# A change to a kernel

A Trainium2 kernel in raw Bass. Each change is traced through the code before it is run; then its result is given, and at the end why.

## The inputs

From the reference program:

~~~python
D_MODEL = 1024
BATCH = 1
SEQ = 256
DEPTH = 2
DEC_BATCH = 8
DEC_SEQ = 1
PAST_LEN = 1024
PAGE_SIZE = 128
N_A_LAYERS = DEPTH // 2
N_B_LAYERS = DEPTH - N_A_LAYERS
CHUNK = 128
D_A = D_MODEL
A_GROUPS = 8
A_GROUP_DIM = D_A // A_GROUPS
N_HEADS = 8
HEAD_DIM = D_MODEL // (2 * N_HEADS)
V_DIM = 2 * HEAD_DIM
ROT_DIM = HEAD_DIM // 4
ROPE_THETA = 500000.0
Q_BLOCK = 128
N_EXPERTS = 16
N_EXPERT_GROUPS = 4
EXPERTS_PER_GROUP = N_EXPERTS // N_EXPERT_GROUPS
TOP_K = 2
D_EXPERT = 512
DEEPNORM_ALPHA = (2 * DEPTH) ** 0.25
DEEPNORM_BETA = (8 * DEPTH) ** -0.25
LN_EPS = 1e-5
kernel_name = 'yoco_gmlp_diffattn_moe_step'
~~~

The reference program's inputs, by name, type and shape:

~~~text
x_prompt: float32 [1, 256, 1024]
x_sample: float32 [8, 1, 1024]
cache_k: float32 [80, 128, 8, 2, 64]
cache_v: float32 [80, 128, 8, 128]
page_table: int32 [8, 8]
c_prompt: float32 [1, 1024]
c_sample: float32 [8, 1024]
ada_w: float32 [2, 1024, 6144]
ada_b: float32 [2, 6144]
ln_g: float32 [2, 2, 1024]
ln_b: float32 [2, 2, 1024]
a_w_in: float32 [1, 1024, 2048]
a_ln_g: float32 [1, 1024]
a_ln_b: float32 [1, 1024]
a_w_s: float32 [1, 8, 128, 128]
a_b_s: float32 [1, 8, 128]
a_w_out: float32 [1, 1024, 1024]
kv_w_k: float32 [1024, 1024]
kv_w_v: float32 [1024, 1024]
b_w_q: float32 [1, 1024, 1024]
b_lam_q1: float32 [1, 64]
b_lam_k1: float32 [1, 64]
b_lam_q2: float32 [1, 64]
b_lam_k2: float32 [1, 64]
b_subln_g: float32 [1, 128]
b_w_o: float32 [1, 1024, 1024]
router_w: float32 [1024, 16]
router_bias: float32 [16]
moe_w_gate: float32 [2, 16, 1024, 512]
moe_w_up: float32 [2, 16, 1024, 512]
moe_w_down: float32 [2, 16, 512, 1024]
~~~

## The kernel

This version passes the check below. Parts that the changes do not touch are left out, as marked.

~~~python
import math
from contextlib import ExitStack, contextmanager
import numpy as np
import concourse.bass as bass
from concourse import mybir
F32 = mybir.dt.float32
F32R = mybir.dt.float32r
I32 = mybir.dt.int32
ALU = mybir.AluOpType
ACT = mybir.ActivationFunctionType
AX = mybir.AxisListType
P = 128
D = 1024
C = D // P
TP = 256
NB = 8
T = TP + NB
DEPTH = 2
NE = 16
EG = 4
FE = 512
FB = FE // P
H = 8
HD = 64
PAST = 1024
PAGE = 128
NPG = PAST // PAGE
POOLN = 80
ROT = HD // 4
ALPHA = (2 * DEPTH) ** 0.25
EPS = 1e-5
LAM_INIT = 0.8 - 0.6 * math.exp(-0.3 * 1)
NEG = -1e30
SLOTS = 6
TILE = 4096
NBANK = 4
TOP = 2
SLOT_N = TOP * T
SPAN = P
PACK = SLOT_N + SPAN
NK = -(-SLOT_N // P)
LAST = SLOT_N - (NK - 1) * P
NR = 1 + NB
PAIRS = ((2, 0), (1, 3), (4, 5))
LOADS = [("k", 0), ("k", 1)] + [x for m in range(NB - 2) for x in (("k", m + 2), ("v", m))] + [("v", NB - 2), ("v", NB - 1)]
K_ID, K_ROT, K_ONE, K_TRI, K_MASK, K_IOTA, K_PART = 0, 128, 256, 384, 512, 768, 768 + T
K_N = 768 + T + 5
V_LNG, V_LNB, V_AG, V_AB, V_SUB, V_N = 0, 32, 64, 72, 80, 81
# ... lines 49 to 77 left out
def cache_slot(kind, seq, k):
    j = LOADS.index((kind, seq))
    return PAIRS[j % 3][k], 4 * (j // 3 + 1)
class Tally:
    def __init__(self, sem):
        self.sem, self.n, self.turn = sem, 0, None
    def add(self, k=1):
        self.n += k
        return self.value()
    def value(self, back=0):
        v = self.n - back
        return v if self.turn is None else self.turn + v
@contextmanager
def turns(eng, count, per):
    before = {t: t.n for t in per}
    with eng.Fori(0, count) as i:
        for t, k in per.items():
            t.turn = i * k
        yield i
    for t, k in per.items():
        assert t.n - before[t] == k, (t.sem, t.n - before[t], k)
        t.turn = None
        t.n = before[t] + k * count
def build(nc, a, o):
    with ExitStack() as ctx:
        place = {}
        def sb(name, shape, dt=F32):
            place[name] = -(-nc.sbuf_base // 32) * 32
            return ctx.enter_context(nc.sbuf_tensor(name, shape, dt))
        def rounded(name, of, first, n):
            return nc.alloc_sbuf_tensor_at(name, [P, n], F32R, offset=place[of] + 4 * first)[:, :]
        def sem(name):
            return ctx.enter_context(nc.semaphore(name))
        wring = sb("wring", [P, SLOTS, TILE])
        kst = sb("kst", [P, K_N])
        xT = sb("xT", [P, C, T])
        hT = sb("hT", [P, C, T])
        yT = sb("yT", [P, C, T])
        reg1 = sb("reg1", [P, C * PACK])
        reg2 = sb("reg2", [P, C * PACK])
# ... lines 118 to 120 left out
        tokB = sb("tokB", [P, 2, D])
        ws2 = sb("ws2", [P, 16, P])
# ... lines 123 to 130 left out
        mT = sb("mT", [P, 48, NR])
# ... lines 132 to 157 left out
        abT = reg1[:, 0:2 * C * T].rearrange("p (c t) -> p c t", t=T)
        crows = reg1[:, 2 * C * T:C * PACK]
        cqT = reg2[:, 0:C * T].rearrange("p (c t) -> p c t", t=T)
# ... lines 161 to 175 left out
        xlo = rounded("xlo", "tok4", D, D).rearrange("p (c n) -> p c n", n=P)
        whi = [rounded(f"whi{q}", of, first, 2048).rearrange("p (k n) -> p k n", n=512)
               for q, (of, first) in enumerate((("ws2", 0), ("hT", 0), ("tok4", 2 * D), ("yT", 0)))]
        wlo = rounded("wlo", "wring", 0, SLOTS * TILE).rearrange("p (s n) -> p s n", s=SLOTS)
        def quarter(ring, q, slot):
            return ring[:, slot, (q % 2) * 2048:(q % 2 + 1) * 2048].rearrange("p (k n) -> p k n", n=512)
        cos, sin = flatB[:, 0:T], flatB[:, T:2 * T]
# ... lines 183 to 194 left out
        uT = abT[:, 0:C, :]
# ... lines 196 to 202 left out
        def mrow(l, n):
            if l == 1 and 6 <= n <= 8:
                return flatB[0:NR, NB * (NPG + 1) * 16:NB * (NPG + 1) * 16 + 512]
            rows = mrows if l == 0 and n < 10 else qtok
            return rows[0:NR, (n % 2) * 512:(n % 2 + 1) * 512]
        def before(l, n):
            if (l, n) in ((1, 7), (1, 8)):
                return l, n - 1
            return (l, n - 2) if n >= 2 else (l - 1, n + 10)
        pj = [ctx.enter_context(nc.psum_tensor(f"pj{i}", [P, 512], F32)) for i in range(NBANK)]
        tb = [ctx.enter_context(nc.psum_tensor(f"tb{i}", [P, 512], F32)) for i in range(2)]
        gu = [ctx.enter_context(nc.psum_tensor(f"gu{i}", [P, 512], F32)) for i in range(2)]
# ... lines 215 to 217 left out
        slot_in = [sem(f"slot{i}_in") for i in range(SLOTS)]
# ... lines 219 to 222 left out
        pj_done, pj_evac = sem("pj_done"), sem("pj_evac")
        tb_done, tb_evac = sem("tb_done"), sem("tb_evac")
        st_done = sem("st_done")
        dve_own = sem("dve_own")
        op_ready = sem("op_ready")
        act_in = sem("act_in")
        act_out = sem("act_out")
        sq_ready = sem("sq_ready")
        hi_ready = sem("hi_ready")
        lo_ready = sem("lo_ready")
        part_used = sem("part_used")
        xhi_ready = sem("xhi_ready")
# ... lines 235 to 243 left out
        at = {}
        block = ctx.enter_context(nc.Block())
        @block.tensor
        def _(pe):
# ... lines 248 to 251 left out
            uses = at["uses"] = []
            def loaded(s, k=1, turn=0):
                loads[s] += 16 * k
                pe.wait_ge(slot_in[s], turn + loads[s])
            def operand():
                pe.wait_ge(op_ready, op.add())
            def squares():
                pe.wait_ge(sq_ready, sqn.add())
            def group(rows, n, pairs):
                k = banks[0]
                banks[0] += 1
                if k >= NBANK:
                    pe.wait_ge(pj_evac, g.value(NBANK - 1))
                out = pj[k % NBANK][0:rows, 0:n]
                for j, (lhsT, rhs) in enumerate(pairs):
                    m = pe.matmul(out, lhsT, rhs, start=(j == 0), stop=(j == len(pairs) - 1))
                m.then_inc(pj_done, 1)
                g.add()
            def turned(rows, src):
                k = banks[0] % NBANK
                banks[0] += 1
                pe.wait_ge(pj_evac, g.value(NBANK - 1))
                for c in range(4):
                    m = pe.transpose(pj[k][0:rows, c * P:(c + 1) * P], src[:, c, :], ident)
                m.then_inc(pj_done, 1)
                g.add()
            def small(parts):
                if b.n >= 2:
                    pe.wait_ge(tb_evac, b.value(1))
                bank = tb[b.n % 2]
                for (rows, c0, n), fn in parts:
                    m = fn(bank[0:rows, c0:c0 + n])
                m.then_inc(tb_done, 1)
                b.add()
            def emptied():
                pe.wait_ge(tb_evac, b.value())
            def tr(src, rows=P):
                return lambda dst: pe.transpose(dst, src, ident[0:rows, 0:rows])
            def mm(lhsT, rhs, start=True, stop=True):
                return lambda dst: pe.matmul(dst, lhsT, rhs, start=start, stop=stop)
            def project(s, src, turn=0):
                loaded(s, turn=turn)
                w = wring[:, s, :].rearrange("p (k n) -> p k n", n=512)
                for f in range(4):
                    group(P, T, [(w[:, k, f * P:(f + 1) * P], src[:, k, :]) for k in range(C)])
                uses.append((s, g.n))
            def stat(src, which):
                for k in range(C):
                    m = pe.matmul(st[which][:, :], kst[:, K_ONE:K_ONE + P], src[:, k, :],
                                  start=(k == 0), stop=(k == C - 1))
                m.then_inc(st_done, 1)
                sd.add()
            def norm(src, beside=lambda: None):
                stat(src, 0)
                beside()
                squares()
                stat(sqT, 1)
            def to_tokens(src):
                for q in range(2):
                    small([((NB, c * P, P), tr(src[:, 4 * q + c, TP:T])) for c in range(4)])
                for j in range(2):
                    for q in range(2):
                        small([((P, c * P, P), tr(src[:, 4 * q + c, j * P:(j + 1) * P])) for c in range(4)])
            row_group = {}
            def ada_tile(l, n, s, count=None):
                if count is None:
                    loaded(s)
                else:
                    pe.wait_ge(slot_in[s], count)
                w = wring[:, s, :].rearrange("p (k n) -> p k n", n=512)
                group(NR, 512, [(cT[:, k, :], w[:, k, :]) for k in range(C)])
                row_group[l, n] = g.n
                uses.append((s, g.n))
            def ada_turn(l, n):
                pe.wait_ge(pj_evac, row_group[l, n])
                small([((P, 16 * c, NR), tr(mrow(l, n)[:, c * P:(c + 1) * P], NR)) for c in range(4)])
                at[f"turn{l}_{n}"] = b.n
# ... lines 329 to 347 left out
            for q in range(2):
                small([((P, c * P, P), tr(ws[:, 4 * q + c, :])) for c in range(4)])
            ada_tile(0, 4, 4)
            operand()
            for s in (5, 0, 1, 2):
                project(s, hT)
            at["uv"] = g.n
            ada_turn(0, 4)
            pe.wait_ge(pj_evac, g.n)
# ... lines 357 to 365 left out
                       for i in range(2) for j in range(2)])
            ada_turn(0, 6)
            ada_tile(0, 7, 5)
            operand()
            for s in (0, 1):
                project(s, uT)
            at["a_out"] = g.n
            ada_turn(0, 7)
            ada_tile(0, 8, 2)
            operand()
            def beside():
                ada_turn(0, 8)
                ada_tile(0, 9, 3)
# ... lines 379 to 425 left out
                def part(q, slot):
                    pe.wait_ge(lo_ready, lo.add())
                    hi, low = whi[q], quarter(wlo, q, slot)
                    for k in range(4):
                        c = 4 * (q % 2) + k
                        for n, (x, w) in enumerate(((xhi, hi), (xhi, low), (xlo, hi))):
                            m = pe.matmul(gu[q // 2][:, :], x[:, c, :], w[:, k, :],
                                          start=(c == 0 and n == 0), stop=(c == C - 1 and n == 2))
                    m.then_inc(part_used, 1)
                    used.add()
# ... lines 436 to 450 left out
                def step(s, behind=True, turn=0):
                    pe.wait_ge(xe_ready, xn.add())
                    for q in range(4):
                        part(q, s + q // 2)
                    loads[s] += 16
                    loads[s + 1] += 16
                    if behind:
                        down(s + 2, turn)
                    pe.wait_ge(a_ready, an.add())
                    small([((P, f * P, P), tr(atok[:, f * P:(f + 1) * P])) for f in range(FB)])
# ... lines 461 to 487 left out
            def more_pe(l):
# ... lines 489 to 491 left out
                with pe.If(many):
                    x, p_, ev = Tally(m["x"]), Tally(m["piece"]), Tally(m["evac"])
                    ev.add()
                    with turns(pe, NE, {x: 2, p_: 32 * 24, ev: 24}):
                        for half in range(2):
                            pe.wait_ge(m["x"], x.add())
                            for rnd in range(12):
# ... lines 499 to 508 left out
                                i.then_inc(m["done"], 1)
                                pe.wait_ge(m["evac"], ev.add())
                with pe.Else():
                    pe.nop()
# ... lines 513 to 515 left out
            operand()
            def beside():
                ada_turn(1, 2)
                ada_tile(1, 3, 3)
            norm(yT, beside)
            ada_turn(1, 3)
            ada_tile(1, 4, 4)
            operand()
            for s in (5, 2, 0, 1):
                project(s, xT)
            at["kv"] = g.n
            ada_turn(1, 4)
            operand()
            for s in (3, 4):
                project(s, hT)
            at["q"] = g.n
            for src, ready in ((uT, at["kv"]), (cqT, at["q"])):
                pe.wait_ge(pj_evac, ready)
                for h in range(H):
                    small([((P, 0, T), mm(kst[:, K_ROT:K_ROT + P], src[:, h, :]))])
# ... lines 536 to 556 left out
            def spread(s):
                for n in range(2):
                    group(P, 512, [(ident[0:NB, s:s + 1].to_broadcast([NB, P]), qtok[0:NB, n * 512:(n + 1) * 512])])
                at[f"spread{s}"] = g.n
# ... lines 561 to 630 left out
            squares()
            small([((P, 0, H * NB), mm(kst[:, K_ONE:K_ONE + P], sqT[:, :, TP:T]))])
            at["rms_sample"] = b.n
            operand()
            for s in (3, 4):
                project(s, hT)
            at["b_out"] = g.n
            ada_tile(1, 10, 5)
            operand()
# ... lines 640 to 648 left out
        def _(sp):
            free = [None] * SLOTS
            done = [0]
            def slot(s, n=512):
                return wring[:, s, :].rearrange("p (k n) -> p k n", n=n)
            def load(s, src, groups=None, n=512):
                if free[s]:
                    sp.wait_ge(*free[s])
                sp.dma_start(slot(s, n), src).then_inc(slot_in[s], 16)
                if groups is None:
                    user, done[0] = at["uses"].pop(0)
                    assert user == s
                else:
                    done[0] += groups
                free[s] = (pj_done, done[0])
            def ada(l, n, s):
                load(s, columns("ada_w", n, l))
            def columns(name, n, l=None):
                w = a[name] if l is None else a[name][l]
                return w.rearrange("(k p) n -> p k n", p=P)[:, :, n * 512:(n + 1) * 512]
# ... lines 669 to 719 left out
                def parts(e, both):
                    return part_used, 4 * NE * l + 4 * e + (4 if both else 2)
                def result(e):
                    return pj_done, at[f"moe{l}"] + 2 * (e + 1)
                def step(s, e):
                    if e < NE:
                        load(s, gate[e], 0)
                        load(s + 1, up[e], 0)
                        free[s], free[s + 1] = parts(e, False), parts(e, True)
                    if e > 0:
                        load(s + 2, down[e - 1], 0, D)
                        free[s + 2] = result(e - 1)
# ... lines 732 to 763 left out
            def pages(cache, seq, k, s, sem_, value):
                with sp.Fori(0, 4) as i:
                    page = sp.value_load(ptab[0:1, bass.ds(seq * NPG + 4 * k + i, 1)], min_val=0, max_val=POOLN - 1)
                    sp.wait_ge(sem_, value)
                    sp.dma_start(wring[:, s, bass.ds(i * D, D)],
                                 cache[bass.ds(page, 1)].rearrange("a p n -> p (a n)")).then_inc(slot_in[s], 16)
            def used(kind, seq, k):
                if kind == "k":
                    return keys_used, 2 * seq + k + 1
                return (pj_done, at[f"values{seq}"]) if k else (values_used, seq + 1)
# ... lines 774 to 795 left out
        def _(pool):
# ... lines 797 to 815 left out
            def clear(l):
                pool.wait_ge(tb_evac, at[f"router{l}"])
                pool.memset(reg2[:], 0.0).then_inc(yg_clear, 1)
# ... lines 819 to 821 left out
            pool.wait_ge(tb_evac, at["k_tok"])
            pool.dma_start(o["k_prompt"][0].rearrange("(j p) h c d -> p j (h c d)", p=P), tokB[:]).then_inc(stored["kp"], 16)
            pool.dma_start(o["k_sample"].rearrange("b t h c d -> (b t) (h c d)"), ksm[0:NB, :]).then_inc(stored["ks"], 16)
            pool.wait_ge(tb_evac, at["v2_tok"])
# ... lines 826 to 829 left out
        def _(act):
            g, inp = Tally(pj_evac), Tally(act_in)
            banks = [0]
            def evac(dst, func=ACT.Copy, rows=P, n=T):
                bank = pj[banks[0] % NBANK]
                banks[0] += 1
                act.wait_ge(pj_done, g.add())
                act.activation(dst, bank[0:rows, 0:n] if n < 512 or rows < P else bank[:, :].rearrange("p (f n) -> p f n", n=P), func).then_inc(pj_evac, 1)
            def evac_wide(dst, rows):
                evac(dst if rows < P else dst.rearrange("p (f n) -> p f n", n=P), rows=rows, n=512)
            def answer(dst, src, func, **kw):
                act.wait_ge(act_in, inp.add())
                act.activation(dst, src, func, **kw).then_inc(act_out, 1)
            sd = Tally(st_done)
            def square(src):
                act.wait_ge(act_in, inp.add())
                act.activation(sqT[:], src, ACT.Square).then_inc(sq_ready, 1)
            def norm(src, beside=lambda: None):
                square(src)
                beside()
                act.wait_ge(st_done, sd.add(2))
                act.activation(rs[:], st[1][:, :], ACT.Sqrt, bias=epsc[:, 0:1], scale=1.0 / D).then_inc(act_out, 1)
            def rows(l, n):
                if l or n >= 2:
                    act.wait_ge(tb_done, at["turn%d_%d" % before(l, n)])
                evac(mrow(l, n), rows=NR, n=512)
            act.wait_ge(rows_in, 16 * 8)
            act.activation(crow, crow, ACT.Silu).then_inc(c_silu, 1)
            for n in range(5):
                rows(0, n)
            for f in range(2 * C):
                evac(abT[:, f, :], ACT.Gelu_apprx_tanh)
            act.wait_ge(pool_own, 1)
            norm(zT, lambda: rows(0, 5))
            rows(0, 6)
            rows(0, 7)
            for f in range(C):
                evac(yT[:, f, :])
            rows(0, 8)
            norm(yT[:], lambda: rows(0, 9))
            rows(0, 10)
            def moe(l):
# ... lines 872 to 882 left out
                slots = list(at[f"moe{l}_loads"])
                def high(q, s, turn=0, first=False):
                    s += q // 2
                    if q % 2 == 0:
                        slots[s] += 16
                        act.wait_ge(slot_in[s], turn + slots[s])
                    if not first:
                        act.wait_ge(part_used, used.add())
                    act.activation(whi[q], quarter(wring, q, s), ACT.Copy).then_inc(hi_ready, 1)
                def tokens_high(e):
                    first = act.value_load(starts[0:1, bass.ds(e, 1)], min_val=0, max_val=SLOT_N)
                    act.activation(xhi, xg[:, :, bass.ds(first, P)], ACT.Copy).then_inc(xhi_ready, 1)
# ... lines 895 to 907 left out
                def down(e):
                    first = act.value_load(starts[0:1, bass.ds(e, 1)], min_val=0, max_val=SLOT_N)
                    act.wait_ge(pj_evac, g.value())
                    for d in range(2):
                        evac(yg[:, 4 * d:4 * d + 4, bass.ds(first, P)], n=512)
# ... lines 913 to 949 left out
                for c in range(C):
                    evac(yT[:, c, :])
            moe(0)
            rows(1, 2)
            norm(yT[:], lambda: rows(1, 3))
            rows(1, 4)
            for f in range(2 * C):
                evac(abT[:, f, :])
            for f in range(C):
                evac(cqT[:, f, :])
            rows(1, 5)
            answer(lams[0:1, 2:4], lams[0:1, 0:2], ACT.Exp)
            def spread(s):
                if s >= 2:
                    act.wait_ge(keys_used, 2 * (s - 1))
                for n in range(2):
                    evac(qbc[:, s % 2, n * 512:(n + 1) * 512].rearrange("p (f n) -> p f n", n=P), n=512)
            def rms(cols, name):
                act.wait_ge(tb_evac, at[name])
                act.activation(yT[:, :, cols], yT[:, :, cols], ACT.Sqrt).then_inc(act_out, 1)
            act.wait_ge(stored["ks"], 16)
            spread(0)
            for s in range(NB + 2):
# ... lines 973 to 983 left out
                if s == NB:
                    act.wait_ge(tb_evac, at["heads"])
                    act.activation(sqT[:, :, 0:TP], hT[:, :, 0:TP], ACT.Square).then_inc(sq_ready, 1)
                if s >= 2:
                    if s >= 3:
                        act.wait_ge(tb_done, at[f"rows{s - 3}"])
                    for n in range(2):
                        evac(osb[0:H, n * 512:(n + 1) * 512], rows=H, n=512)
# ... lines 992 to 997 left out
                    rows(1, 9)
                if s == NB:
                    rms(slice(0, TP), "rms")
            act.wait_ge(act_in, inp.add())
            act.activation(sqT[:, :, TP:T], hT[:, :, TP:T], ACT.Square).then_inc(sq_ready, 1)
            rms(slice(TP, T), "rms_sample")
            for f in range(C):
                evac(yT[:, f, :])
            rows(1, 10)
            norm(yT[:])
            moe(1)
# ... lines 1009 to 1011 left out
        def _(dve):
# ... lines 1013 to 1015 left out
            def link(ins):
                ins.then_inc(dve_own, 1)
                dve.wait_ge(dve_own, own.add())
            def last_empty():
                dve.wait_ge(tb_evac, tbe.value())
            def batch():
                dve.wait_ge(tb_done, tbe.value() + 1)
                return tb[tbe.n % 2]
            def empty(ins):
                ins.then_inc(tb_evac, 1)
                tbe.add()
            def ready(ins):
                ins.then_inc(op_ready, 1)
                dve.wait_ge(op_ready, op.add())
            def ask(ins):
                ins.then_inc(act_in, 1)
                inp.add()
            def answered(n=1):
                dve.wait_ge(act_out, out.add(n))
            def mod_rows(l, n):
                bank = batch()[:, 0:64].rearrange("p (c r) -> p c r", r=16)[:, :, 0:NR]
                plus = 1.0 if (n // 2) % 3 else 0.0
                bias = adabT[:, 48 * l + 4 * n:48 * l + 4 * n + 4].unsqueeze(2).to_broadcast([P, 4, NR])
                empty(dve.scalar_tensor_tensor(mT[:, 4 * n:4 * n + 4, :], bank, plus, bias, ALU.add, ALU.add))
            def modulate(sh, sc):
                for c in range(C):
                    dve.tensor_scalar(hT[:, c, 0:TP], xT[:, c, 0:TP], mT[:, sc + c, 0:1], mT[:, sh + c, 0:1],
                                      ALU.mult, ALU.add)
                link(dve.tensor_tensor(hT[:, :, TP:T], xT[:, :, TP:T], mT[:, sc:sc + C, 1:NR], ALU.mult))
                ready(dve.tensor_tensor(hT[:, :, TP:T], hT[:, :, TP:T], mT[:, sh:sh + C, 1:NR], ALU.add))
            def residual(gate, groups):
                link(dve.tensor_scalar(xT[:], xT[:], ALPHA, None, ALU.mult))
                if groups:
                    dve.wait_ge(pj_evac, groups)
                for c in range(C):
                    dve.scalar_tensor_tensor(yT[:, c, 0:TP], yT[:, c, 0:TP], mT[:, gate + c, 0:1], xT[:, c, 0:TP],
                                             ALU.mult, ALU.add)
                link(dve.tensor_tensor(yT[:, :, TP:T], yT[:, :, TP:T], mT[:, gate:gate + C, 1:NR], ALU.mult))
                ready(dve.tensor_tensor(yT[:, :, TP:T], yT[:, :, TP:T], xT[:, :, TP:T], ALU.add))
            def across(x):
                return x.unsqueeze(1).to_broadcast([P, C, T])
            def norm(src, dst, g0, b0, beside=lambda: None):
                dve.wait_ge(st_done, sd.add())
                ask(dve.scalar_tensor_tensor(src, across(st[0][:, :]), -1.0 / D, src, ALU.mult, ALU.add))
                sd.add()
                beside()
                answered()
                link(dve.reciprocal(rs[:], rs[:]))
                link(dve.tensor_tensor(src, src, across(rs[:]), ALU.mult))
                for c in range(C):
                    i = dve.tensor_scalar(dst[:, c, :], src[:, c, :], vT[:, g0 + c:g0 + c + 1], vT[:, b0 + c:b0 + c + 1],
                                          ALU.mult, ALU.add)
                return i
            def tokens(sample, prompt):
                for q in range(2):
                    empty(dve.tensor_copy(sample[0:NB, q * 512:(q + 1) * 512], batch()[0:NB, :]))
                for j in range(2):
                    for q in range(2):
                        empty(dve.tensor_copy(prompt[:, j, q * 512:(q + 1) * 512], batch()[:, :]))
# ... lines 1075 to 1087 left out
            for q in range(2):
                empty(dve.tensor_copy(wsT[:, 4 * q:4 * q + 4, :], batch()[:, :].rearrange("p (c t) -> p c t", c=4)))
            last_empty()
            modulate(0, 8)
            mod_rows(0, 4)
            ready(norm(zT, zT, V_AG, V_AB))
            mod_rows(0, 5)
            tokens(tokA[:, 2, :], tokA)
            dve.wait_ge(small_in, 16 * 9)
            for q in range(4):
                both = sqT[:, 2 * (q % 2):2 * (q % 2) + 2, 0:TP]
                mix = both.rearrange("p g (j i) -> p g j i", j=2)
# ... lines 1100 to 1103 left out
            mix = rs[:, 0:64].rearrange("p (c b) -> p c b", b=NB)
            link(dve.tensor_tensor(mix, zT[:, :, TP:T], ws00[:].unsqueeze(2).to_broadcast([P, C, NB]), ALU.mult))
            link(dve.tensor_tensor(mix, mix, bsb[:, :, 0:1].to_broadcast([P, C, NB]), ALU.add))
            ready(dve.tensor_tensor(uT[:, :, TP:T], uT[:, :, TP:T], mix, ALU.mult))
            mod_rows(0, 6)
            mod_rows(0, 7)
            residual(16, at["a_out"])
            link(norm(yT[:], xT, V_LNG, V_LNB, lambda: mod_rows(0, 8)))
            mod_rows(0, 9)
            last_empty()
            def reduce(dst, src, op):
                link(dve.tensor_reduce(dst, src, AX.X, op))
            def first_max(dst, src, keys, shape):
                reduce(one[:], src, ALU.max)
                link(dve.tensor_tensor(dst, src, one[:].to_broadcast(shape), ALU.is_equal))
                link(dve.tensor_tensor(dst, dst, keys, ALU.mult))
                reduce(one[:], dst, ALU.max)
                link(dve.tensor_tensor(dst, dst, one[:].to_broadcast(shape), ALU.is_equal))
            dve.wait_ge(pool_own, 3)
            def more_dve(l):
                m = more[l]
                many = dve.value_load(starts[0:1, 3 * NE:3 * NE + 1], min_val=0, max_val=1)
                with dve.If(many):
                    done, silu, ev, x, ms = (Tally(m[n]) for n in ("done", "silu", "evac", "x", "mask"))
                    dve.memset(upT, 0.0).then_inc(m["evac"], 1)
                    dve.wait_ge(m["evac"], ev.add())
                    with turns(dve, NE, {done: 24, silu: 8, ev: 24, x: 2, ms: 18}) as e:
                        for half in range(2):
# ... lines 1132 to 1134 left out
                            dve.wait_ge(m["mask"], ms.add())
                            dve.tensor_copy(xe, xg[:, :, bass.ds(first, P)]).then_inc(m["x"], 1)
                            x.add()
                            for rnd in range(12):
# ... lines 1139 to 1142 left out
                                else:
# ... lines 1144 to 1146 left out
                                    i = dve.tensor_tensor(row, row, upT[:, 1:2, :], ALU.add)
                                i.then_inc(m["evac"], 1)
                                dve.wait_ge(m["evac"], ev.add())
                with dve.Else():
                    dve.nop()
            def moe(l):
                modulate(24, 32)
                empty(dve.tensor_copy(lgT[:], batch()[0:NE, 0:T]))
                bank = batch()[:, 0:3 * NE].rearrange("p (j e) -> p j e", e=NE)
                dve.tensor_copy(lg[:, 0:2, :], bank[:, 0:2, :])
# ... lines 1157 to 1209 left out
                def low(q, s):
                    s += q // 2
                    dve.wait_ge(hi_ready, hn.add())
                    dve.tensor_tensor(quarter(wlo, q, s), quarter(wring, q, s), whi[q].bitcast(F32),
                                      ALU.subtract).then_inc(lo_ready, 1)
# ... lines 1215 to 1231 left out
                def tokens_low(e):
                    first = dve.value_load(starts[0:1, bass.ds(e, 1)], min_val=0, max_val=SLOT_N)
                    dve.wait_ge(xhi_ready, xh.add())
                    dve.tensor_tensor(xlo, xg[:, :, bass.ds(first, P)], xhi.bitcast(F32), ALU.subtract).then_inc(xe_ready, 1)
# ... lines 1236 to 1273 left out
                    mod_rows(1, 1)
                residual(40, at[f"moe{l}_end"])
            moe(0)
            ready(norm(yT[:], xT, V_LNG + 8, V_LNB + 8, lambda: mod_rows(1, 2)))
            mod_rows(1, 3)
            last_empty()
            modulate(0, 8)
            mod_rows(1, 4)
            dve.wait_ge(rotary_in, 16)
            for x in (uT, cqT):
                for h in range(H):
                    turned = sqT[:, h, :]
# ... lines 1286 to 1329 left out
            def rms(cols):
                answered()
                link(dve.reciprocal(yT[:, :, cols], yT[:, :, cols]))
                return dve.scalar_tensor_tensor(hT[:, :, cols], hT[:, :, cols], subg[:, 0:1], yT[:, :, cols],
                                                ALU.mult, ALU.mult)
# ... lines 1335 to 1409 left out
                                            sS[:, s].rearrange("p g x -> p x g"), AX.X, ALU.max))
                if s == NB:
                    rms(slice(0, TP))
            mod_rows(1, 9)
            mix = rs[:, 0:64].rearrange("p (h b) -> p h b", b=NB)
            link(dve.tensor_tensor(mix, zT[:, :, TP:T], wnew.rearrange("p b h -> p h b"), ALU.mult))
            ask(dve.tensor_tensor(hT[:, :, TP:T], hT[:, :, TP:T], mix, ALU.add))
            empty(dve.tensor_scalar(yT[:, :, TP:T], batch()[:, 0:H * NB].rearrange("p (h b) -> p h b", b=NB),
                                    1.0 / P, EPS, ALU.mult, ALU.add))
            ready(rms(slice(TP, T)))
            residual(16, at["b_out"])
            link(norm(yT[:], xT, V_LNG + 16, V_LNB + 16))
            last_empty()
# ... lines 1423 to 1427 left out
_OUTS = [("y_prompt", (1, TP, D)), ("y_sample", (NB, 1, D)), ("k_prompt", (1, TP, H, 2, HD)),
         ("v_prompt", (1, TP, H, P)), ("k_sample", (NB, 1, H, 2, HD)), ("v_sample", (NB, 1, H, P)),
         ("chunk_v_sample", (1, NB, 1, D))]
def kernel(**inputs):
# ... lines 1432 to 1437 left out
    ins = {n[3:]: nc.dram_tensor(n, v.shape, mybir.dt.from_np(v.dtype), kind="ExternalInput").ap()
           for n, v in arrays.items()}
    outs = {n: nc.dram_tensor(f"out_{n}", s, F32, kind="ExternalOutput").ap() for n, s in _OUTS}
# ... lines 1441 to 1444 left out
~~~

## The check

Each version is built for the chip and then run in the instruction-level simulator with its race detector on. The run must end, and the outputs must be finite and agree with the reference within bounds. A version can fail by a data race, a semaphore race, a deadlock, NaN or inf, wrong values, a read of memory that it has not written, or a refusal by the build. The simulator fills memory that was never written with NaN and refuses most reads of bytes that still belong to an earlier tile.

## Change 1, to the kernel above

~~~diff
--- before.py
+++ after.py
@@ -176,6 +176,17 @@
         xlo = rounded("xlo", "tok4", D, D).rearrange("p (c n) -> p c n", n=P)
         whi = [rounded(f"whi{q}", of, first, 2048).rearrange("p (k n) -> p k n", n=512)
                for q, (of, first) in enumerate((("ws2", 0), ("hT", 0), ("tok4", 2 * D), ("yT", 0)))]
+        yR, hR = (rounded(f"{n}_rounded", n, 0, C * T).rearrange("p (c t) -> p c t", t=T) for n in ("yT", "hT"))
+        uR = rounded("u_rounded", "reg1", 0, C * T).rearrange("p (c t) -> p c t", t=T)
+        sR = rounded("s_rounded", "reg2", C * T, C * T).rearrange("p (c t) -> p c t", t=T)
+        half_c, half_s, half_w, half_b = (
+            rounded(f"half_{of}_{first}", of, first, 2048).rearrange("p (k n) -> p k n", n=256)
+            for of, first in (("reg2", 0), ("reg2", C * T), ("ws2", 0), ("tokB", 0)))
+        dense = {"a_in": (yR, hR, (half_c, half_b)), "a_out": (hR, uR, (half_c, half_b)),
+                 "kv": (yR, sR, (half_w, half_c)), "q": (yR, hR, (half_w, half_s)),
+                 "b_out": (uR, hR, (half_c, half_w))}
+        def features(ring, slot, h):
+            return ring[:, slot, :].rearrange("p (k n) -> p k n", n=512)[:, :, 256 * h:256 * (h + 1)]
         wlo = rounded("wlo", "wring", 0, SLOTS * TILE).rearrange("p (s n) -> p s n", s=SLOTS)
         def quarter(ring, q, slot):
             return ring[:, slot, (q % 2) * 2048:(q % 2 + 1) * 2048].rearrange("p (k n) -> p k n", n=512)
@@ -228,6 +239,11 @@
         act_in = sem("act_in")
         act_out = sem("act_out")
         sq_ready = sem("sq_ready")
+        source_ready = sem("source_ready")
+        source_high = sem("source_high")
+        source_low = sem("source_low")
+        tile_high = sem("tile_high")
+        tile_low = sem("tile_low")
         hi_ready = sem("hi_ready")
         lo_ready = sem("lo_ready")
         part_used = sem("part_used")
@@ -257,13 +273,14 @@
                 pe.wait_ge(op_ready, op.add())
             def squares():
                 pe.wait_ge(sq_ready, sqn.add())
-            def group(rows, n, pairs):
+            def group(rows, n, pairs, before=lambda j: None):
                 k = banks[0]
                 banks[0] += 1
                 if k >= NBANK:
                     pe.wait_ge(pj_evac, g.value(NBANK - 1))
                 out = pj[k % NBANK][0:rows, 0:n]
                 for j, (lhsT, rhs) in enumerate(pairs):
+                    before(j)
                     m = pe.matmul(out, lhsT, rhs, start=(j == 0), stop=(j == len(pairs) - 1))
                 m.then_inc(pj_done, 1)
                 g.add()
@@ -289,11 +306,22 @@
                 return lambda dst: pe.transpose(dst, src, ident[0:rows, 0:rows])
             def mm(lhsT, rhs, start=True, stop=True):
                 return lambda dst: pe.matmul(dst, lhsT, rhs, start=start, stop=stop)
-            def project(s, src, turn=0):
-                loaded(s, turn=turn)
-                w = wring[:, s, :].rearrange("p (k n) -> p k n", n=512)
-                for f in range(4):
-                    group(P, T, [(w[:, k, f * P:(f + 1) * P], src[:, k, :]) for k in range(C)])
+            low, sl = Tally(tile_low), Tally(source_low)
+            tiles, halves = at["tiles"], at["halves"] = [], []
+            def project(s, name, first):
+                xh, xl, highs = dense[name]
+                loads[s] += 16
+                tiles.append((s, loads[s], name, first))
+                for h in range(2):
+                    pe.wait_ge(tile_low, low.add())
+                    for f in range(2):
+                        cols = slice(f * P, (f + 1) * P)
+                        hi, lo = highs[h][:, :, cols], features(wlo, s, h)[:, :, cols]
+                        def split(j):
+                            if first and h == 0 and f == 0 and j % 6 == 0:
+                                pe.wait_ge(source_low, sl.add())
+                        group(P, T, [(w[:, k, :], x[:, k, :]) for k in range(C) for w, x in ((hi, xh), (hi, xl), (lo, xh))], split)
+                    halves.append(g.n)
                 uses.append((s, g.n))
             def stat(src, which):
                 for k in range(C):
@@ -348,9 +376,8 @@
             for q in range(2):
                 small([((P, c * P, P), tr(ws[:, 4 * q + c, :])) for c in range(4)])
             ada_tile(0, 4, 4)
-            operand()
-            for s in (5, 0, 1, 2):
-                project(s, hT)
+            for n, s in enumerate((5, 0, 1, 2)):
+                project(s, "a_in", n == 0)
             at["uv"] = g.n
             ada_turn(0, 4)
             pe.wait_ge(pj_evac, g.n)
@@ -366,9 +393,8 @@
                        for i in range(2) for j in range(2)])
             ada_turn(0, 6)
             ada_tile(0, 7, 5)
-            operand()
-            for s in (0, 1):
-                project(s, uT)
+            for n, s in enumerate((0, 1)):
+                project(s, "a_out", n == 0)
             at["a_out"] = g.n
             ada_turn(0, 7)
             ada_tile(0, 8, 2)
@@ -520,14 +546,12 @@
             norm(yT, beside)
             ada_turn(1, 3)
             ada_tile(1, 4, 4)
-            operand()
-            for s in (5, 2, 0, 1):
-                project(s, xT)
+            for n, s in enumerate((5, 2, 0, 1)):
+                project(s, "kv", n == 0)
             at["kv"] = g.n
             ada_turn(1, 4)
-            operand()
-            for s in (3, 4):
-                project(s, hT)
+            for n, s in enumerate((3, 4)):
+                project(s, "q", n == 0)
             at["q"] = g.n
             for src, ready in ((uT, at["kv"]), (cqT, at["q"])):
                 pe.wait_ge(pj_evac, ready)
@@ -631,9 +655,8 @@
             squares()
             small([((P, 0, H * NB), mm(kst[:, K_ONE:K_ONE + P], sqT[:, :, TP:T]))])
             at["rms_sample"] = b.n
-            operand()
-            for s in (3, 4):
-                project(s, hT)
+            for n, s in enumerate((3, 4)):
+                project(s, "b_out", n == 0)
             at["b_out"] = g.n
             ada_tile(1, 10, 5)
             operand()
@@ -840,7 +863,30 @@
             def answer(dst, src, func, **kw):
                 act.wait_ge(act_in, inp.add())
                 act.activation(dst, src, func, **kw).then_inc(act_out, 1)
-            sd = Tally(st_done)
+            sd, ready = Tally(st_done), Tally(source_ready)
+            highs = [0]
+            def source_split(name, src, parts):
+                for p in range(4):
+                    act.wait_ge(source_ready, ready.add() if p < parts else ready.value())
+                    act.activation(dense[name][0][:, 2 * p:2 * p + 2, :], src[:, 2 * p:2 * p + 2, :],
+                                   ACT.Copy).then_inc(source_high, 1)
+            def tile_split():
+                n, h = divmod(highs[0], 2)
+                highs[0] += 1
+                s, count, name, first = at["tiles"][n]
+                if h == 0:
+                    act.wait_ge(slot_in[s], count)
+                if not first:
+                    act.wait_ge(pj_done, at["halves"][2 * (n - 1) + h])
+                act.activation(dense[name][2][h], features(wring, s, h), ACT.Copy).then_inc(tile_high, 1)
+            def projected(dst, func=ACT.Copy):
+                count = dst.shape[1] // 4
+                for t in range(count):
+                    for h in range(2):
+                        for f in range(2):
+                            evac(dst[:, 4 * t + 2 * h + f, :], func)
+                        if t + 1 < count:
+                            tile_split()
             def square(src):
                 act.wait_ge(act_in, inp.add())
                 act.activation(sqT[:], src, ACT.Square).then_inc(sq_ready, 1)
@@ -855,16 +901,21 @@
                 evac(mrow(l, n), rows=NR, n=512)
             act.wait_ge(rows_in, 16 * 8)
             act.activation(crow, crow, ACT.Silu).then_inc(c_silu, 1)
-            for n in range(5):
+            for n in range(4):
                 rows(0, n)
-            for f in range(2 * C):
-                evac(abT[:, f, :], ACT.Gelu_apprx_tanh)
+            tile_split()
+            source_split("a_in", hT, 4)
+            tile_split()
+            rows(0, 4)
+            projected(abT, ACT.Gelu_apprx_tanh)
             act.wait_ge(pool_own, 1)
             norm(zT, lambda: rows(0, 5))
             rows(0, 6)
+            for _ in range(2):
+                tile_split()
             rows(0, 7)
-            for f in range(C):
-                evac(yT[:, f, :])
+            source_split("a_out", uT, 1)
+            projected(yT)
             rows(0, 8)
             norm(yT[:], lambda: rows(0, 9))
             rows(0, 10)
@@ -950,13 +1001,17 @@
                 for c in range(C):
                     evac(yT[:, c, :])
             moe(0)
+            for _ in range(2):
+                tile_split()
             rows(1, 2)
             norm(yT[:], lambda: rows(1, 3))
+            source_split("kv", xT, 4)
             rows(1, 4)
-            for f in range(2 * C):
-                evac(abT[:, f, :])
-            for f in range(C):
-                evac(cqT[:, f, :])
+            projected(abT)
+            tile_split()
+            source_split("q", hT, 4)
+            tile_split()
+            projected(cqT)
             rows(1, 5)
             answer(lams[0:1, 2:4], lams[0:1, 0:2], ACT.Exp)
             def spread(s):
@@ -998,11 +1053,13 @@
                     rows(1, 9)
                 if s == NB:
                     rms(slice(0, TP), "rms")
+            for _ in range(2):
+                tile_split()
             act.wait_ge(act_in, inp.add())
             act.activation(sqT[:, :, TP:T], hT[:, :, TP:T], ACT.Square).then_inc(sq_ready, 1)
             rms(slice(TP, T), "rms_sample")
-            for f in range(C):
-                evac(yT[:, f, :])
+            source_split("b_out", hT, 1)
+            projected(yT)
             rows(1, 10)
             norm(yT[:])
             moe(1)
@@ -1037,12 +1094,31 @@
                 plus = 1.0 if (n // 2) % 3 else 0.0
                 bias = adabT[:, 48 * l + 4 * n:48 * l + 4 * n + 4].unsqueeze(2).to_broadcast([P, 4, NR])
                 empty(dve.scalar_tensor_tensor(mT[:, 4 * n:4 * n + 4, :], bank, plus, bias, ALU.add, ALU.add))
-            def modulate(sh, sc):
+            def modulate(sh, sc, dense_next):
+                link(dve.tensor_tensor(hT[:, :, TP:T], xT[:, :, TP:T], mT[:, sc:sc + C, 1:NR], ALU.mult))
+                link(dve.tensor_tensor(hT[:, :, TP:T], hT[:, :, TP:T], mT[:, sh:sh + C, 1:NR], ALU.add))
                 for c in range(C):
-                    dve.tensor_scalar(hT[:, c, 0:TP], xT[:, c, 0:TP], mT[:, sc + c, 0:1], mT[:, sh + c, 0:1],
-                                      ALU.mult, ALU.add)
-                link(dve.tensor_tensor(hT[:, :, TP:T], xT[:, :, TP:T], mT[:, sc:sc + C, 1:NR], ALU.mult))
-                ready(dve.tensor_tensor(hT[:, :, TP:T], hT[:, :, TP:T], mT[:, sh:sh + C, 1:NR], ALU.add))
+                    i = dve.tensor_scalar(hT[:, c, 0:TP], xT[:, c, 0:TP], mT[:, sc + c, 0:1], mT[:, sh + c, 0:1],
+                                          ALU.mult, ALU.add)
+                    if dense_next and c % 2:
+                        i.then_inc(source_ready, 1)
+                if not dense_next:
+                    ready(i)
+            lows, high, sh = [0], Tally(tile_high), Tally(source_high)
+            def tile_split():
+                n, h = divmod(lows[0], 2)
+                lows[0] += 1
+                s, _, name, _ = at["tiles"][n]
+                dve.wait_ge(tile_high, high.add())
+                dve.tensor_tensor(features(wlo, s, h), features(wring, s, h), dense[name][2][h].bitcast(F32),
+                                  ALU.subtract).then_inc(tile_low, 1)
+            def source_split(name, src):
+                xh, xl, _ = dense[name]
+                for p in range(4):
+                    two = slice(2 * p, 2 * p + 2)
+                    dve.wait_ge(source_high, sh.add())
+                    dve.tensor_tensor(xl[:, two, :], src[:, two, :], xh[:, two, :].bitcast(F32),
+                                      ALU.subtract).then_inc(source_low, 1)
             def residual(gate, groups):
                 link(dve.tensor_scalar(xT[:], xT[:], ALPHA, None, ALU.mult))
                 if groups:
@@ -1054,7 +1130,7 @@
                 ready(dve.tensor_tensor(yT[:, :, TP:T], yT[:, :, TP:T], xT[:, :, TP:T], ALU.add))
             def across(x):
                 return x.unsqueeze(1).to_broadcast([P, C, T])
-            def norm(src, dst, g0, b0, beside=lambda: None):
+            def norm(src, dst, g0, b0, beside=lambda: None, dense_next=False):
                 dve.wait_ge(st_done, sd.add())
                 ask(dve.scalar_tensor_tensor(src, across(st[0][:, :]), -1.0 / D, src, ALU.mult, ALU.add))
                 sd.add()
@@ -1065,6 +1141,8 @@
                 for c in range(C):
                     i = dve.tensor_scalar(dst[:, c, :], src[:, c, :], vT[:, g0 + c:g0 + c + 1], vT[:, b0 + c:b0 + c + 1],
                                           ALU.mult, ALU.add)
+                    if dense_next and c % 2:
+                        i.then_inc(source_ready, 1)
                 return i
             def tokens(sample, prompt):
                 for q in range(2):
@@ -1088,11 +1166,18 @@
             for q in range(2):
                 empty(dve.tensor_copy(wsT[:, 4 * q:4 * q + 4, :], batch()[:, :].rearrange("p (c t) -> p c t", c=4)))
             last_empty()
-            modulate(0, 8)
+            modulate(0, 8, True)
+            tile_split()
+            source_split("a_in", hT)
+            tile_split()
             mod_rows(0, 4)
+            for _ in range(6):
+                tile_split()
             ready(norm(zT, zT, V_AG, V_AB))
             mod_rows(0, 5)
             tokens(tokA[:, 2, :], tokA)
+            for _ in range(2):
+                tile_split()
             dve.wait_ge(small_in, 16 * 9)
             for q in range(4):
                 both = sqT[:, 2 * (q % 2):2 * (q % 2) + 2, 0:TP]
@@ -1104,8 +1189,11 @@
             mix = rs[:, 0:64].rearrange("p (c b) -> p c b", b=NB)
             link(dve.tensor_tensor(mix, zT[:, :, TP:T], ws00[:].unsqueeze(2).to_broadcast([P, C, NB]), ALU.mult))
             link(dve.tensor_tensor(mix, mix, bsb[:, :, 0:1].to_broadcast([P, C, NB]), ALU.add))
-            ready(dve.tensor_tensor(uT[:, :, TP:T], uT[:, :, TP:T], mix, ALU.mult))
+            dve.tensor_tensor(uT[:, :, TP:T], uT[:, :, TP:T], mix, ALU.mult).then_inc(source_ready, 1)
+            source_split("a_out", uT)
             mod_rows(0, 6)
+            for _ in range(2):
+                tile_split()
             mod_rows(0, 7)
             residual(16, at["a_out"])
             link(norm(yT[:], xT, V_LNG, V_LNB, lambda: mod_rows(0, 8)))
@@ -1150,7 +1238,7 @@
                 with dve.Else():
                     dve.nop()
             def moe(l):
-                modulate(24, 32)
+                modulate(24, 32, False)
                 empty(dve.tensor_copy(lgT[:], batch()[0:NE, 0:T]))
                 bank = batch()[:, 0:3 * NE].rearrange("p (j e) -> p j e", e=NE)
                 dve.tensor_copy(lg[:, 0:2, :], bank[:, 0:2, :])
@@ -1274,11 +1362,23 @@
                     mod_rows(1, 1)
                 residual(40, at[f"moe{l}_end"])
             moe(0)
-            ready(norm(yT[:], xT, V_LNG + 8, V_LNB + 8, lambda: mod_rows(1, 2)))
+            def beside():
+                mod_rows(1, 2)
+                for _ in range(2):
+                    tile_split()
+            norm(yT[:], xT, V_LNG + 8, V_LNB + 8, beside, True)
+            source_split("kv", xT)
             mod_rows(1, 3)
             last_empty()
-            modulate(0, 8)
+            modulate(0, 8, True)
+            for _ in range(6):
+                tile_split()
+            tile_split()
+            source_split("q", hT)
+            tile_split()
             mod_rows(1, 4)
+            for _ in range(2):
+                tile_split()
             dve.wait_ge(rotary_in, 16)
             for x in (uT, cqT):
                 for h in range(H):
@@ -1410,13 +1510,18 @@
                                             sS[:, s].rearrange("p g x -> p x g"), AX.X, ALU.max))
                 if s == NB:
                     rms(slice(0, TP))
+            for _ in range(2):
+                tile_split()
             mod_rows(1, 9)
             mix = rs[:, 0:64].rearrange("p (h b) -> p h b", b=NB)
             link(dve.tensor_tensor(mix, zT[:, :, TP:T], wnew.rearrange("p b h -> p h b"), ALU.mult))
             ask(dve.tensor_tensor(hT[:, :, TP:T], hT[:, :, TP:T], mix, ALU.add))
             empty(dve.tensor_scalar(yT[:, :, TP:T], batch()[:, 0:H * NB].rearrange("p (h b) -> p h b", b=NB),
                                     1.0 / P, EPS, ALU.mult, ALU.add))
-            ready(rms(slice(TP, T)))
+            rms(slice(TP, T)).then_inc(source_ready, 1)
+            source_split("b_out", hT)
+            for _ in range(2):
+                tile_split()
             residual(16, at["b_out"])
             link(norm(yT[:], xT, V_LNG + 16, V_LNB + 16))
             last_empty()
~~~

### Trace

**Step 1, hunks in order.**
- Views: F32R aliases over yT, hT, reg1, reg2, ws2 and tokB, the `dense` table, and `features`, half of a wring slot.
- Five new semaphores: `source_ready`, `source_high`, `source_low`, `tile_high`, `tile_low`.
- PE `group` gains the `before(j)` hook. `project` now waits `tile_low` per half and `source_low` in the first group. Five `operand()` calls go.
- PE call sites: a_in (5,0,1,2), a_out (0,1), kv (5,2,0,1), q (3,4), b_out (3,4).
- ACT: `source_split`, `tile_split`, `projected`, and new orderings around `rows`.
- DVE: `modulate` is reordered, its own `tile_split` and `source_split` are added, `norm` gains `dense_next`, and calls are placed among `mod_rows`.

**Step 2, views and bounds.** reg2 holds 8*656 = 5248 words. `half_c` takes 0..2047, `sR` 2112..4223 and `half_s` 2112..4159, all inside. ws2 and tokB each hold 2048 words, exactly one half tile of 8*256. The view names (`half_reg2_0`, `half_reg2_2112`, `half_ws2_0`, `half_tokB_0`) are distinct. `tiles, halves = at["tiles"], at["halves"] = [], []` binds both target pairs to the same lists. No new PSUM or GpSimd operand appears: ACT reads and writes SBUF, and DVE subtracts SBUF operands that start at partition 0. Bounds and legality hold here.

**Step 3, removed op_ready waits.** Does the count still match? PE loses five: a_in, a_out, kv, q, b_out. DVE loses five `ready` calls: `modulate(0, 8)` twice, the uT product, the layer-0 closing norm, and the sample `rms`. `modulate(24, 32, False)` keeps its `ready(i)`. Five against five.

The replacement chain is DVE `source_ready`, ACT `source_high`, DVE `source_low`, PE. In `modulate` the sample columns are linked before the chunks, so ACT reading `hT[:, 2p:2p+2, :]` after increment p+1 sees both column ranges. PE's hook fires at j = 0, 6, 12, 18 of 24 pairs, four waits, matching four increments per source.

**Step 4, split counts.** ACT a_in: two explicit, then `projected(abT, ...)` with count 16//4 = 4 gives 3*2 = 6, in all 8. DVE a_in: 2 + 6 = 8. PE waits `tile_low` 4*2 = 8 times. a_out: ACT 2+2, DVE 2+2. kv: 2+6 on both. q and b_out: 2+2 on both. The totals agree, but totals do not settle order.

**Step 5, a_in on three queues.** Could DVE's place for the six splits block PE? The orders are:
- PE: wsT transposes (two `small`), `ada_tile(0, 4, 4)`, project slots 5, 0, 1, 2, `at["uv"] = g.n`, then `ada_turn(0, 4)`.
- ACT: `rows(0, 0..3)`, `tile_split()`, `source_split("a_in", hT, 4)`, `tile_split()`, `rows(0, 4)`, `projected(abT, ...)`.
- DVE: two wsT batches, `last_empty()`, `modulate(0, 8, True)`, `tile_split()`, `source_split`, `tile_split()`, `mod_rows(0, 4)`, `for _ in range(6): tile_split()`.

First trip, slot 5: ACT raises `tile_high` to 1, DVE raises `tile_low` to 1, the sources reach 4, and ACT and DVE then raise the second half to 2. PE takes `tile_low` 1 and 2 and runs four groups. ACT runs `rows(0, 4)`, evacuates two groups, splits slot 0 half 0 (`tile_high` = 3), evacuates two more and splits half 1 (`tile_high` = 4). The slot 0 load is assumed to have arrived, which only helps.

Second trip, slot 0, h = 0: PE executes `pe.wait_ge(tile_low, low.add())` with value 3. The third `tile_low` increment belongs to DVE's third `tile_split`, the first of the six, which comes after `mod_rows(0, 4)`.

**Step 6, does `mod_rows(0, 4)` wait for a later PE point?** It calls `batch()`, which does `dve.wait_ge(tb_done, tbe.value() + 1)`. The two wsT batches are the last ones consumed. After the two wsT `small` calls, PE's printed sequence has no further `small` until `ada_turn(0, 4)`: `ada_tile` and `project` use `group`, which increments `pj_done`. So the awaited `tb_done` comes from the transpose inside `ada_turn(0, 4)`, behind `project` of slots 0, 1 and 2.

The cycle is: PE at `tile_low` >= 3 needs DVE's third split; DVE sits in `batch()` and needs PE's `ada_turn(0, 4)`; that is behind PE's wait in program order. An engine's instruction stream does not pass its own wait, so nothing breaks it.

Might an unconsumed earlier batch satisfy the wait? `small` and `batch` step through the same bank order, and the data of `mod_rows(0, 4)` is the turn of row tile 4, so its batch is that turn. An earlier batch would mean a pairing that the code before the change did not have; there PE and DVE both put the (0,4) turn next after wsT.

ACT cannot release either side. After `tile_high` 4 it waits in `evac` for the first group of slot 0, on `pj_done`.

**Step 7, the other stages for the same order.**
- a_out: its first two DVE splits precede the mix loop. `mod_rows(0, 6)` comes before the last two, and PE's `ada_turn(0, 6)` precedes `project`, so that wait is met.
- kv: the six splits stand before `mod_rows(1, 4)`, while `ada_turn(1, 4)` follows the kv projection. This is the order that a_in lacks.
- q: its last two splits follow `mod_rows(1, 4)`, whose turn precedes the q projection.
- b_out: no `mod_rows` stands between its splits of the second tile and the projection.

**Step 8, memory reuse, briefly.** kv's `half_c` is later overwritten by cqT evacuation, after ACT has evacuated every kv group. q's `half_s` shares words with `sR`, written only after those same evacuations. tokB as `half_b` must be free of the rotary tables; the rotary load is left out, so that is not settled. It lies past the a_in stage in any case.

**Step 9, weighing.** The a_in cycle holds on every schedule. It is reached early, after the first projected tile and before any output. The uncertain tokB reuse ranks below it. The forecast is a run in which PE waits for `tile_low` 3 and DVE for `tb_done` until the run is stopped as a deadlock.

Verdict before the run: it deadlocks (chance of passing: 3 in 100).

### Result

The version deadlocked.

~~~text
DeadlockException: Deadlock detected!
simulate(): machine quiescent with 19 timeline(s) still parked — deadlock:
  core 0 I-299: parked on SemWait { wait: SyncWait { sync_type: semaphore, id: 135, ant_name: Some("tile_low"), wait_mode: sem_ge_imm, wait_value: Some(3), wait_reg: None }, receive_overhead_ns: 12 }
  core 0 I-4877: parked on SemWait { wait: SyncWait { sync_type: semaphore, id: 121, ant_name: Some("pj_done"), wait_mode: sem_ge_imm, wait_value: Some(13), wait_reg: None }, receive_overhead_ns: 0 }
  core 0 I-6726: parked on SemWait { wait: SyncWait { sync_type: semaphore, id: 124, ant_name: Some("tb_evac"), wait_mode: sem_ge_imm, wait_value: Some(21), wait_reg: None }, receive_overhead_ns: 8 }
  core 0 I-6781: parked on SemWait { wait: SyncWait { sync_type: semaphore, id: 121, ant_name: Some("pj_done"), wait_mode: sem_ge_imm, wait_value: Some(10), wait_reg: None }, receive_overhead_ns: 8 }
  core 0 I-8068: parked on SemWait { wait: SyncWait { sync_type: semaphore, id: 123, ant_name: Some("tb_done"), wait_mode: sem_ge_imm, wait_value: Some(14), wait_reg: None }, receive_overhead_ns: 7 }
[cut]
~~~

## Trying a fix

Steps 5 and 6 found it: I-299 is the tensor queue at `tile_low` 3, I-8068 likely the vector queue in `mod_rows(0, 4)` at `tb_done` 14. The message is cut. The last six a_in splits must precede `mod_rows(0, 4)`.

~~~diff
--- before.py
+++ after.py
@@ -1171,7 +1171,7 @@
             source_split("a_in", hT)
             tile_split()
-            mod_rows(0, 4)
             for _ in range(6):
                 tile_split()
+            mod_rows(0, 4)
             ready(norm(zT, zT, V_AG, V_AB))
             mod_rows(0, 5)
~~~

The six splits then need only `tile_high`, which the scalar queue raises as it empties the projection banks, so the tensor queue reaches `ada_turn(0, 4)` and releases `mod_rows(0, 4)`. No count changes, and the gate columns are first read in `residual(16, at["a_out"])`. The risk is a fault hidden so far, mainly the reuse of tokB, ws2 or reg2 against left-out loads. That is less likely than a pass. Chance of passing: 80 in 100.

The patched version failed with a data race.

~~~text
RaceCondition: Single-core race (core 0)
WRITE(half_ws2_0_61) without proper synchronization with prior op WRITE(ws2) which is Activation instruction #360, but this WRITE is only synchronized with Activation instructions through #357.
Prior Instruction I-7549 : ACT Activation wait:S[pj_done]>=173 out=[dt.float32@ws2_set:[[2048, 8], [1, 512]]] in=[dt.float32@pj0_set:[[512, 8], [1, 512]], 0, 1, 0] func=ActivationFunctionType.Copy  update:S[pj_evac]++1
Current Instruction I-7554 : ACT Activation out=[dt.float32r@half_ws2_0_61_set:[[2048, 128], [1, 2048]]] in=[dt.float32@wring_set+12544:[[24576, 128], [512, 8], [1, 256]], 0, 1, 0] func=ActivationFunctionType.Copy  update:S[tile_high]++1
~~~

### A second try, on top of the first

The deadlock is gone, and a race that it hid now shows. Scalar instruction I-7549, after `pj_done` 173, writes eight partitions of ws2, likely `osb`. I-7554 then writes `half_ws2_0`, synchronized only through scalar instruction 357, not 360. In the b_out stage the scalar queue runs two `tile_split()` calls straight after the sequence loop. The second writes `half_w`, which is ws2. Nothing between waits for that evacuation or for the tensor queue's turn of those rows. The repair must supply both. `rms(slice(TP, T), "rms_sample")` waits on `tb_evac`, behind the last attention turns. The second split therefore belongs after it, and the vector split must move too, or its `tile_high` wait would block the `ask` that the scalar queue needs.

~~~diff
--- before.py
+++ after.py
@@ -1054,10 +1054,10 @@
                 if s == NB:
                     rms(slice(0, TP), "rms")
-            for _ in range(2):
-                tile_split()
+            tile_split()
             act.wait_ge(act_in, inp.add())
             act.activation(sqT[:, :, TP:T], hT[:, :, TP:T], ACT.Square).then_inc(sq_ready, 1)
             rms(slice(TP, T), "rms_sample")
             source_split("b_out", hT, 1)
+            tile_split()
             projected(yT)
             rows(1, 10)
@@ -1511,6 +1511,5 @@
                 if s == NB:
                     rms(slice(0, TP))
-            for _ in range(2):
-                tile_split()
+            tile_split()
             mod_rows(1, 9)
             mix = rs[:, 0:64].rearrange("p (h b) -> p h b", b=NB)
@@ -1521,5 +1520,5 @@
             rms(slice(TP, T)).then_inc(source_ready, 1)
             source_split("b_out", hT)
-            for _ in range(2):
+            for _ in range(3):
                 tile_split()
             residual(16, at["b_out"])
~~~

Both queues still make four b_out splits, now in the order split, source, split, which the tensor queue consumes as `tile_low`, four `source_low`, `tile_low`. The `tb_evac` wait for `rms_sample` follows the turns that read the ws2 rows, so it orders their evacuation as well. The remaining risk is a fault later in b_out or in `moe(1)`, or a bound missed in the values. The stages before this point ran without a report, so a pass is likelier. Chance of passing: 82 in 100.

The patched version passed the check.

The run confirms both repairs together; the patched version was not run on a chip. The second repair cures the race but adds more order than it needs: the second b_out split now stands behind the whole `rms_sample` exchange and the source split on both queues, which gives up its place before them. That the `rms_sample` wait covers the turns reading ws2 was a guess at left-out lines. No run tested the second patch's edits apart.

## Why change 1 failed

The rule for the deadlock comes from the code: a queue does not pass its own unmet wait, and each side's increment stood behind the other's. In the passing kernel `mod_rows(0, 4)` stood in the same place, but `project` waited for nothing that the vector queue did after `modulate`. A chip should hang as well, since the Trainium skill's hang page lists unsatisfiable semaphore waits as a cause (not run).

The rule for the race comes from the first try's run: two writes by the scalar queue to the same bytes need a wait or an explicit drain that covers the first write, and program order is not counted as one. The readers of the first data have to be finished too. Before the change, the printed b_out lines wrote nothing into ws2 between the sequence loop and the projection. The change made ws2 serve as `half_w` there, so the scalar queue's last write to ws2 in the loop came to need order right after the loop.

The trace in hindsight. The forecast was right. Steps 5 and 6 decided it: they gave `tile_low` 3 against `ada_turn(0, 4)`, and step 6 placed ACT in `evac` on slot 0's first group, which fits `pj_done` 10. One sentence is false: step 8 says that the tokB reuse lies past the a_in stage, but `dense["a_in"]` names `half_b`, so ACT already writes tokB in the second split of a_in's first tile.

Step 8 also did not weigh the b_out reuse of ws2, and that is where the first try's run stopped, on a data race. The result settles step 6's question whether an earlier, unconsumed batch could satisfy `batch()`: `tb_done` 14 stayed unmet. Step 8's tokB doubt rested on left-out rotary lines. The failing run did not settle it, but the patched version keeps the same use of tokB and passed. Step 7 cleared the later stages of the a_in order. The failing run did not test that, but the patched version ran through them without a deadlock.

To carry over. When a projection gains a wait for each tile on another engine's split, list everything that engine does between its splits; a wait there for work that the projecting engine issues behind its own wait for a later split closes a cycle. Total counts that agree do not exclude it. Then, for each buffer that a split writes, find its last write and last reads, those by the same queue included, and the wait that covers them.
